# A change to a kernel

A Trainium2 kernel in Tile for eight cores. Each change is traced through the code before it is run; then its result is given, and at the end why.

## The inputs

From the reference program:

~~~python
D_MODEL = 4096
BATCH = 1
SEQ = 256
DEPTH = 1
D_MIX = D_MODEL
D_GLA = D_MIX // 2
D_S5 = D_MIX - D_GLA
GLA_HEADS = 4
GLA_DK_TOTAL = D_GLA // 2
GLA_DK = GLA_DK_TOTAL // GLA_HEADS
GLA_DV = D_GLA // GLA_HEADS
GLA_GATE_RANK = 16
GLA_GATE_TAU = 16.0
GLA_CHUNK = 64
S5_GROUP = 16
S5_GROUPS = D_S5 // S5_GROUP
S5_STATE = 64
S5_DT_MIN = 1e-3
S5_DT_MAX = 1e-1
DEEPNORM_ALPHA = (2.0 * DEPTH) ** 0.25
DEEPNORM_BETA = (8.0 * DEPTH) ** -0.25
NORM_EPS = 1e-5
SPLIT_IDX = (
    GLA_DK_TOTAL,
    2 * GLA_DK_TOTAL,
    2 * GLA_DK_TOTAL + D_GLA,
    2 * GLA_DK_TOTAL + D_GLA + GLA_GATE_RANK,
    2 * GLA_DK_TOTAL + 2 * D_GLA + GLA_GATE_RANK,
    2 * GLA_DK_TOTAL + 2 * D_GLA + GLA_GATE_RANK + D_S5,
)
D_IN = 2 * GLA_DK_TOTAL + 2 * D_GLA + GLA_GATE_RANK + 2 * D_S5
kernel_name = 'hymba_gla_s5_deepnorm_adaln'
_first_inputs = setup_float32
_narrow_inputs = setup_float32
~~~

The reference program's inputs, by name, type and shape, before any split over the cores:

~~~text
x: bfloat16 [1, 256, 4096]
c: bfloat16 [1, 4096]
w_ada: bfloat16 [1, 4096, 12288]
b_ada: bfloat16 [1, 12288]
w_in: bfloat16 [1, 4096, 10256]
w_gla_gate: bfloat16 [1, 16, 1024]
b_gla_gate: bfloat16 [1, 1024]
gla_norm_g: bfloat16 [1, 512]
s5_lambda_re: bfloat16 [1, 128, 64]
s5_lambda_im: bfloat16 [1, 128, 64]
s5_log_dt: bfloat16 [1, 128]
s5_b_re: bfloat16 [1, 128, 64, 16]
s5_b_im: bfloat16 [1, 128, 64, 16]
s5_c_re: bfloat16 [1, 128, 16, 64]
s5_c_im: bfloat16 [1, 128, 16, 64]
s5_d: bfloat16 [1, 2048]
w_glu: bfloat16 [1, 2048, 2048]
b_glu: bfloat16 [1, 2048]
w_out: bfloat16 [1, 4096, 4096]
ln_g: bfloat16 [1, 4096]
ln_b: bfloat16 [1, 4096]
~~~

## The kernel

This version passes the check below.

~~~python
import math
from concourse import mybir
import concourse.bass as bass
from concourse.libnrt import PhysicalAddress, get_dma_mask_from_physical
from concourse.replica_groups import logical_to_physical_core_id
BF = mybir.dt.bfloat16
F32 = mybir.dt.float32
ALU = mybir.AluOpType
ACT = mybir.ActivationFunctionType
ALL8 = ("core_a", "core_b", "hbm")
HEAD = ("core_a", "core_b")
ALPHA = 2.0 ** 0.25
EPS = 1e-5
TWO_PI = 2.0 * math.pi
C1 = 6.28125
C2 = TWO_PI - C1
MAGIC = 12582912.0
DEPTH = 4
def input_shard_spec():
    return {
        "x": (None, None, ALL8),
        "w_out": (None, None, ALL8),
        "w_glu": (None, None, ALL8),
        "b_glu": (None, ALL8),
        "ln_g": (None, ALL8),
        "ln_b": (None, ALL8),
        "s5_lambda_re": (None, ALL8, None),
        "s5_lambda_im": (None, ALL8, None),
        "s5_log_dt": (None, ALL8),
        "s5_b_re": (None, ALL8, None, None),
        "s5_b_im": (None, ALL8, None, None),
        "s5_c_re": (None, ALL8, None, None),
        "s5_c_im": (None, ALL8, None, None),
        "s5_d": (None, ALL8),
        "w_gla_gate": (None, None, HEAD),
        "b_gla_gate": (None, HEAD),
        "gla_norm_g": (None, "hbm"),
    }
def kernel(tc, ins, outs):
    nc = tc.nc
    V, S, G, PE, SP = nc.vector, nc.scalar, nc.gpsimd, nc.tensor, nc.sync
    pid = nc.partition_id()
    out = outs[0]
    from contextlib import ExitStack
    ET = mybir.EngineType
    with ExitStack() as es:
        sb = es.enter_context(tc.sbuf_pool(name="sb", bufs=1))
        wp = es.enter_context(tc.sbuf_pool(name="wp", bufs=14))
        ps = es.enter_context(tc.psum_pool(name="ps", bufs=1))
        pscr = es.enter_context(tc.psum_pool(name="pscr", bufs=2))
        def T(shape, dt, name):
            return sb.tile(shape, dt, name=name)
        def bank(tag, dt=F32):
            n = 512 if dt == F32 else 1024
            return ps.tile([128, n], dt, name="pb_" + tag, tag=tag)
        def scr(dt=F32):
            n = 512 if dt == F32 else 1024
            return pscr.tile([128, n], dt, name="scr_" + ("f" if dt == F32 else "b"), tag="scr")
        xT_all = T([128, 8, 1088], BF, "xT_all")
        modA = [T([128, 8, 2], F32, f"modA{j}") for j in range(4)]
        qk2 = T([128, 2, 512], BF, "qk2")
        y_all = T([128, 8, 2, 256], BF, "y_all")
        ss_all = T([128, 8, 2], F32, "ss_all")
        st_all = [T([128, 8, 6 + 6 * t], F32, f"st_all{t}") for t in range(2)]
        shared = [xT_all, *modA, qk2, y_all, ss_all, *st_all]
        xTf = xT_all[:]
        og_all = xTf[:, :, 0:512]
        os_all = xTf[:, :, 512:1024]
        og_v = og_all.rearrange("p r (a b) -> p r a b", a=2)
        os_v = os_all.rearrange("p r (a b) -> p r a b", a=2)
        yf = y_all[:].rearrange("p r a b -> p r (a b)")
        fin = [yf, og_all]
        NG = 4 + 10
        cc = es.enter_context(tc.collective(replica_groups=[list(range(8))],
                                            shared_outs=[t[:] for t in shared], sems=NG))
        sems = iter(cc.sems)
        es.enter_context(tc.manual_schedule(engines={ET.PE, ET.DVE, ET.Activation, ET.SP, ET.Pool}))
        def gather(dst, src_ap):
            sem = next(sems)
            inc = cc.remote_dma_broadcast_einops(dst, src_ap, remote_sem=sem, repeat="R p f -> S p R f")
            cc.wait_inc(sem, inc, acquire=[dst])
        def send(dst, src, sem, arm, to):
            node = arm.node_id_4
            dp = logical_to_physical_core_id(arm.logical - arm.logical % 8 + to, node)
            mask = get_dma_mask_from_physical(arm.pa.phys, dp)
            pa = PhysicalAddress.from_phys(dp)
            cc.remote_dma(dst, src, remote_sem=sem, pid=pa.pnc, routing_id=arm.pa.rid, dma_engine_mask=mask)
        def incoming(arm, frm):
            node = arm.node_id_4
            sp = logical_to_physical_core_id(arm.logical - arm.logical % 8 + frm, node)
            return get_dma_mask_from_physical(sp, arm.pa.phys).bit_count()
        def gather_to_0(dst, src):
            sem = next(sems)
            for arm in tc.SwitchCoreId([ET.Pool], n=512):
                rank = arm.logical % 8
                send(dst[:, rank, :], src, sem, arm, 0)
                if rank == 0:
                    cc.wait_inc(sem, sum(incoming(arm, q) for q in range(8)), acquire=[dst])
        loads = []
        def ld(o, i):
            h = o.shape[1] // 2
            ld1(o[:, 0:h, :], i[:, 0:h, :])
            ld1(o[:, h:2 * h, :], i[:, h:2 * h, :])
        def ld1(o, i):
            bi = SP.dma_start(out=o, in_=i)
            if len(loads) >= DEPTH:
                tc.add_manual_dep(bi.ins, loads[-DEPTH].ins.name,
                                  mybir.DependencyInfo(mybir.DependencyClass.Sync, mybir.DependencyReason.DATA),
                                  reason="throttle")
            loads.append(bi)
            return bi
        ones_f = T([128, 128], F32, "ones_f")
        V.memset(ones_f[:], 1.0)
        ident_f = T([128, 128], F32, "ident_f")
        G.affine_select(out=ident_f[:], in_=ones_f[:], pattern=[[-1, 128]], compare_op=ALU.is_equal, fill=0.0,
                        base=0, channel_multiplier=1)
        ident = T([128, 128], BF, "ident")
        V.tensor_copy(ident[:], ident_f[:])
        ones_b = T([128, 1], BF, "ones_b")
        V.memset(ones_b[:], 1.0)
        w_ada, w_in, b_ada = ins["w_ada"], ins["w_in"], ins["b_ada"]
        ada_rows = w_ada[0].rearrange("(p k) n -> p k n", p=128)
        def load_ada(j, q):
            off = (pid // 4) * 4096 + (pid % 4) * 256 + 1024 * j
            t = wp.tile([128, 8, 256], BF, name="w")
            ld(t[:], ada_rows[:, 8 * q:8 * q + 8, bass.ds(off, 256)])
            return t
        def load_win(j, off, n):
            t = wp.tile([128, 8, 256], BF, name="w")
            ld(t[:], w_in[0, 1024 * j:1024 * j + 1024, bass.ds(off, n)].rearrange("(k p) n -> p k n", p=128))
            return t
        OQK = (pid % 2) * 1024 + (pid // 2) * 256
        OV = 2048 + pid * 256
        OZG = 4112 + pid * 256
        OU = 4112 + 2048 + pid * 256
        OZS = 4112 + 4096 + pid * 256
        xN = T([128, 2, 512], BF, "xN")
        SP.dma_start(out=xN[:], in_=ins["x"][0].rearrange("(t p) d -> p t d", p=128))
        xTo = T([128, 1088], BF, "xTo")
        SP.dma_start(out=xTo[:, 1024:1088].rearrange("p (a n) -> p a n", a=4),
                     in_=w_in[0, bass.ds(pid * 512, 512), 4096:4112].rearrange("(a p) n -> p a n", p=128))
        warm = T([128, 2], F32, "warm")
        S.activation(warm[:, 0:1], ones_f[:, 0:1], ACT.Tanh)
        c_t = T([128, 32], BF, "c_t")
        SP.dma_start(out=c_t[:], in_=ins["c"][0].rearrange("(p k) -> p k", p=128))
        prm = T([8, 3, 128], BF, "prm")
        ldt8 = T([8, 2], BF, "ldt8")
        b_t = T([128, 2, 8, 16], BF, "b_t")
        cn = T([128, 2, 2, 64], BF, "cn")
        bad = T([1, 4, 256], BF, "bad")
        ada_w = {0: [load_ada(0, 0)]}
        S.dma_start(out=prm[:, 0, :], in_=ins["s5_lambda_re"][0].rearrange("(j e) p -> j (e p)", e=2))
        S.dma_start(out=prm[:, 1, :], in_=ins["s5_lambda_im"][0].rearrange("(j e) p -> j (e p)", e=2))
        S.dma_start(out=ldt8[:], in_=ins["s5_log_dt"][0].rearrange("(j e) -> j e", e=2))
        ada_w[0].append(load_ada(0, 1))
        S.dma_start(out=cn[:, 0], in_=ins["s5_c_re"][0].rearrange("(f g) h p -> (g h) f p", f=2))
        S.dma_start(out=cn[:, 1], in_=ins["s5_c_im"][0].rearrange("(f g) h p -> (g h) f p", f=2))
        ada_w[0].append(load_ada(0, 2))
        bsrc = b_ada[0].rearrange("(g j r n) -> g j r n", j=4, r=4, n=256)
        SP.dma_start(out=bad[:], in_=bsrc[bass.ds(pid // 4, 1), :, bass.ds(pid % 4, 1), :].rearrange("g j r n -> g j (r n)"))
        ada_w[0].append(load_ada(0, 3))
        SP.dma_start(out=b_t[:, 0], in_=ins["s5_b_re"][0].rearrange("(j e) p h -> (e p) j h", e=2))
        SP.dma_start(out=b_t[:, 1], in_=ins["s5_b_im"][0].rearrange("(j e) p h -> (e p) j h", e=2))
        win = {0: [load_win(0, OU, 256)]}
        col = T([128, 4, 2], BF, "col")
        for n, nm in enumerate(("s5_d", "b_glu", "b_gla_gate", "gla_norm_g")):
            SP.dma_start(out=col[:, n, :], in_=ins[nm][0].rearrange("(f q) -> q f", f=2))
        ada_w[1] = [load_ada(1, q) for q in range(4)]
        win[0] += [load_win(0, o, 256) for o in (OQK, OV, OZG)]
        mhalf = T([128, 2], F32, "mhalf")
        V.memset(mhalf[:], -0.5)
        mask = T([128, 128], F32, "mask")
        G.affine_select(out=mask[:], in_=ones_f[:], pattern=[[1, 128]], compare_op=ALU.is_ge, fill=0.0,
                        base=0, channel_multiplier=-1)
        V.memset(mask[0:64, 64:128], 0.0)
        m4 = T([128, 4], F32, "m4")
        V.memset(m4[:], 0.0)
        for j4 in range(4):
            V.memset(m4[32 * j4:32 * j4 + 32, j4:j4 + 1], 1.0)
        nvec = T([128, 32], F32, "nvec")
        G.iota(nvec[:], [[1, 32]], base=0, channel_multiplier=0, allow_small_or_imprecise_dtypes=True)
        seg = T([128, 8, 64], F32, "seg")
        V.memset(seg[:], 1.0)
        V.memset(seg[:, :, 0:1], 0.0)
        s5o = {}
        for nm, shape in (("CA", [128, 2, 8, 9, 32]), ("KT", [128, 2, 8, 128])):
            s5o[nm] = T(shape, BF, nm)
            G.memset(s5o[nm][:], 0.0)
        wgg = T([128, 256], BF, "wgg")
        G.memset(wgg[:], 0.0)
        glT = T([128, 256], BF, "glT")
        G.memset(glT[:], 0.0)
        s5o["W"] = T([128, 2, 2, 8, 128], BF, "W")
        def silu_parts(dst, z, tmp):
            S.activation(tmp, z, ACT.Tanh, scale=0.5)
            V.scalar_tensor_tensor(dst, tmp, 1.0, z, ALU.add, ALU.mult)
        ct = T([128, 32], F32, "ct")
        S.activation(ct[:], c_t[:], ACT.Tanh, scale=0.5)
        pt = scr(BF)
        ptv = pt[:].rearrange("p (a b) -> p a b", a=4)
        for i in range(4):
            for t in range(2):
                PE.transpose(ptv[:, i, 128 * t:128 * t + 128], xN[:, t, 128 * i:128 * i + 128], ident[:])
        V.tensor_copy(xTo[:, 0:1024], pt[:])
        gather(xTf, xTo[:])
        cf = T([128, 32], F32, "cf")
        V.tensor_scalar(cf[:], c_t[:], 0.5, None, ALU.mult)
        sc = T([128, 32], BF, "sc")
        V.scalar_tensor_tensor(sc[:], ct[:], 1.0, cf[:], ALU.add, ALU.mult)
        hT = T([128, 32, 256], BF, "hT")
        xTv = [xT_all[:, kt // 4, 256 * (kt % 4):256 * (kt % 4) + 256] for kt in range(32)]
        gw = [xT_all[:, kt // 4, 1024 + 16 * (kt % 4):1040 + 16 * (kt % 4)] for kt in range(32)]
        prep_cm = tc.sbuf_pool(name="prep", bufs=1)
        prep_pool = prep_cm.__enter__()
        prep = s5_prep(tc, nc, T, prep_pool, scr, dict(prm=prm, ldt8=ldt8, b_t=b_t, cn=cn, ident=ident, ident_f=ident_f,
                                                       nvec=nvec, col=col, out=s5o))
        def step(n=1):
            for _ in range(n):
                next(prep, None)
        def gemv(j):
            pm = bank("b5")
            first = True
            for ctile in range(2):
                PE.matmul(pm[:, ctile:ctile + 1], bad[:, j, 128 * ctile:128 * ctile + 128], ones_b[0:1, 0:1],
                          start=first, stop=False, skip_group_check=True)
                first = False
            for q in range(4):
                for k in range(8):
                    for ctile in range(2):
                        PE.matmul(pm[:, ctile:ctile + 1], ada_w[j][q][:, k, 128 * ctile:128 * ctile + 128],
                                  sc[:, 8 * q + k:8 * q + k + 1], start=False, stop=(q == 3 and k == 7),
                                  skip_group_check=True)
            ms = T([128, 2], F32, f"ms{j}")
            S.copy(ms[:], pm[:, 0:2])
            gather(modA[j][:], ms[:])
        def make_h(j):
            s1 = T([128, 8], F32, f"s1_{j}")
            V.tensor_scalar(s1[:], modA[j][:, 4:8, :].rearrange("p r c -> p (r c)"), 1.0, None, ALU.add)
            sh = modA[j][:, 0:4, :].rearrange("p r c -> p (r c)")
            for i in range(8):
                kt = 8 * j + i
                if i % 2 == 1:
                    S.activation(hT[:, kt, :], xTv[kt], ACT.Identity, scale=s1[:, i:i + 1], bias=sh[:, i:i + 1])
                else:
                    V.tensor_scalar(hT[:, kt, :], xTv[kt], s1[:, i:i + 1], sh[:, i:i + 1], ALU.mult, ALU.add)
        p_u = bank("b0")
        p_qk = bank("b1")
        p_v = bank("b2")
        p_g = bank("b3")
        p_zg = bank("b4")
        def acc_T(pb, w, j, ks=range(8)):
            pv = pb[:].rearrange("p (a b) -> p a b", a=2)
            for k in ks:
                kt = 8 * j + k
                for f in range(2):
                    PE.matmul(pv[:, f, :], w[:, k, 128 * f:128 * f + 128], hT[:, kt, :],
                              start=(kt == 0 and f == 0), stop=(kt == 31), skip_group_check=True)
        def acc_v(w, j):
            for k in range(8):
                kt = 8 * j + k
                for t in range(2):
                    PE.matmul(p_v[:, 256 * t:256 * t + 256], hT[:, kt, 128 * t:128 * t + 128], w[:, k, :],
                              start=(kt == 0 and t == 0), stop=(kt == 31), skip_group_check=True)
        def acc_g(j):
            for kt in range(8 * j, 8 * j + 8):
                i = 32 * (kt % 4)
                PE.matmul(p_g[i:i + 16, 0:256], gw[kt], hT[:, kt, :], start=(kt < 4), stop=(kt >= 28),
                          skip_group_check=True, tile_position=(0, i))
        step(4)
        gemv(0)
        step(1)
        make_h(0)
        step(1)
        for i in range(4):
            SP.dma_start(out=wgg[32 * i:32 * i + 16, :], in_=ins["w_gla_gate"][0])
        win[1] = [load_win(1, OU, 256)]
        ada_w[2] = [load_ada(2, q) for q in range(4)]
        win[1] += [load_win(1, o, 256) for o in (OQK, OV, OZG)]
        badg = T([1, 512], BF, "badg")
        SP.dma_start(out=badg[:], in_=b_ada[0:1, bass.ds(pid * 512 + 8192, 512)])
        win[2] = [load_win(2, OU, 256)]
        ada_w[3] = [load_ada(3, q) for q in range(4)]
        win[2] += [load_win(2, o, 256) for o in (OQK, OV, OZG)]
        lng = T([128, 512], BF, "lng")
        SP.dma_start(out=lng[:], in_=ins["ln_g"][0:1, :].to_broadcast([128, 512]))
        lnb = T([128, 512], BF, "lnb")
        SP.dma_start(out=lnb[:], in_=ins["ln_b"][0:1, :].to_broadcast([128, 512]))
        win[3] = [load_win(3, o, 256) for o in (OU, OQK, OV, OZG)]
        for j in range(3):
            wu, wqk, wv, wzg = win[j]
            acc_T(p_u, wu, j)
            acc_g(j)
            step()
            gemv(j + 1)
            acc_T(p_qk, wqk, j)
            step()
            acc_v(wv, j)
            step()
            make_h(j + 1)
            acc_T(p_zg, wzg, j)
            step()
        step(20)
        prep_cm.__exit__(None, None, None)
        s5 = s5o
        wzs = [load_win(j, OZS, 256) for j in range(4)]
        wgl = []
        for q in range(2):
            t = wp.tile([128, 8, 256], BF, name="w")
            ld(t[:], ins["w_glu"][0, 1024 * q:1024 * q + 1024, :].rearrange("(k p) n -> p k n", p=128))
            wgl.append(t)
        wo = []
        def load_wo(q):
            t = wp.tile([128, 8, 256], BF, name="w")
            tv = t[:].rearrange("p a b -> p (a b)").rearrange("p (a b) -> p a b", a=4)
            ld(tv, ins["w_out"][0, 512 * q:512 * q + 512, :].rearrange("(k p) n -> p k n", p=128))
            wo.append(tv)
        def load_gate(q):
            t = wp.tile([128, 8, 256], BF, name="w")
            tv = t[:].rearrange("p a b -> p (a b)").rearrange("p (a b) -> p a b", a=4)
            ld(tv, ada_rows[:, 4 * q:4 * q + 4, bass.ds(pid * 512 + 8192, 512)])
            return tv
        wgt = [load_gate(q) for q in range(8)]
        for q in range(8):
            load_wo(q)
        late = es.enter_context(tc.sbuf_pool(name="late", bufs=1))
        rot = es.enter_context(tc.sbuf_pool(name="rot", bufs=8))
        def T(shape, dt, name):
            return late.tile(shape, dt, name=name)
        def X(name, shape=(128, 512)):
            return rot.tile(list(shape), F32, name=name, tag="x")
        wu, wqk, wv, wzg = win[3]
        acc_g(3)
        for i in range(4):
            S.copy(glT[32 * i:32 * i + 16, :], p_g[32 * i:32 * i + 16, 0:256])
        S.activation(warm[:, 0:1], mhalf[:, 0:1], ACT.Softplus)
        nbg = T([128, 2], F32, "nbg")
        V.tensor_scalar(nbg[:], s5["colf"][:, 2, :], -1.0, None, ALU.mult)
        acc_T(p_u, wu, 3)
        uT = T([128, 2, 256], BF, "uT")
        uTf = uT[:].rearrange("p a b -> p (a b)")
        V.tensor_copy(uTf, p_u[:])
        uz = T([128, 4, 512], BF, "uz")
        for j4 in range(4):
            V.tensor_scalar(uz[:, j4, :], uTf, m4[:, j4:j4 + 1], None, ALU.mult)
        pl = scr()
        for d in range(2):
            PE.matmul(pl[:, 256 * d:256 * d + 256], wgg[:, 128 * d:128 * d + 128], glT[:], start=(d == 0), stop=True,
                      skip_group_check=True)
        la = X("la")
        for d in range(2):
            S.activation(la[:, 256 * d:256 * d + 256], pl[:, 256 * d:256 * d + 256], ACT.Softplus, scale=-1.0,
                         bias=nbg[:, d:d + 1])
        acc_T(p_qk, wqk, 3)
        qks = T([128, 512], BF, "qks")
        V.tensor_copy(qks[:], p_qk[:])
        qsem = next(sems)
        for arm in tc.SwitchCoreId([ET.Pool], n=512):
            rank = arm.logical % 8
            for to in (rank, rank ^ 1):
                send(qk2[:, rank % 2, :], qks[:], qsem, arm, to)
            cc.wait_inc(qsem, incoming(arm, rank) + incoming(arm, rank ^ 1), acquire=[qk2[:]])
        bc = X("bc", [128, 8, 64])
        bcf = bc[:].rearrange("p a b -> p (a b)")
        V.tensor_tensor_scan(bcf, seg[:].rearrange("p a b -> p (a b)"), la[:], 0.0, ALU.mult, ALU.add)
        bd = X("bd", [128, 8, 64])
        V.tensor_tensor(bd[:], bc[:, :, 63:64].to_broadcast([128, 8, 64]), bc[:], ALU.subtract)
        eb = T([128, 512], F32, "eb")
        ei = T([128, 512], F32, "ei")
        ee = T([128, 512], F32, "ee")
        el = T([128, 8], F32, "el")
        S.activation(ei[:], bcf, ACT.Exp, scale=1.0 / 16)
        S.activation(eb[:], bcf, ACT.Exp, scale=-1.0 / 16)
        S.activation(ee[:], bd[:].rearrange("p a b -> p (a b)"), ACT.Exp, scale=-1.0 / 16)
        S.activation(el[:], bc[:, :, 63], ACT.Exp, scale=-1.0 / 16)
        P = bank("b0")
        Pv = P[:].rearrange("p (r j c) -> p r j c", r=2, j=8)
        first = True
        for j in range(8):
            ft, j4 = j // 4, j % 4
            ur = uz[:, j4, 256 * ft:256 * ft + 256].rearrange("p (c s) -> p c s", s=8)
            for r in range(2):
                for s in range(8):
                    PE.matmul(Pv[:, r, j, :], s5["W"][:, ft, r, 7 - s, :], ur[:, :, s], start=first, stop=(s == 7),
                              skip_group_check=True)
                    first = False
        acc_v(wv, 3)
        vN = T([128, 2, 256], BF, "vN")
        S.copy(vN[:].rearrange("p a b -> p (a b)"), p_v[:])
        S.activation(warm[:, 1:2], el[:, 0:1], ACT.Gelu_apprx_tanh)
        Y = bank("b1")
        Yv = Y[:].rearrange("p (f c i) -> p f c i", f=2, c=32)
        uv = uT[:].rearrange("p f (c i) -> p f c i", i=8)
        first = True
        for ft in range(2):
            for tau in range(8):
                PE.matmul(Yv[:, ft, :, tau:8], s5["KT"][:, ft, tau, :], uv[:, ft, :, 0:8 - tau], start=first,
                          stop=False, skip_group_check=True)
                first = False
        cosb = s5["cosc"][:].unsqueeze(1).to_broadcast([128, 2, 256])
        Pf = P[:].rearrange("p (r n) -> p r n", r=2)
        t1 = X("s5t1", [128, 2, 256])
        t2 = X("s5t2", [128, 2, 256])
        sinc = s5["sinc"]
        V.tensor_tensor(t1[:], Pf, cosb, ALU.mult)
        V.tensor_tensor(t2[:, 0, :], Pf[:, 1, :], sinc[:], ALU.mult)
        V.tensor_tensor(t2[:, 1, :], Pf[:, 0, :], sinc[:], ALU.mult)
        V.tensor_tensor(t1[:, 0, :], t1[:, 0, :], t2[:, 0, :], ALU.add)
        V.tensor_tensor(t1[:, 1, :], t1[:, 1, :], t2[:, 1, :], ALU.subtract)
        R = X("s5R", [128, 2, 256])
        V.tensor_tensor_scan(R[:].rearrange("p r n -> p (r n)"), s5["dec"][:].rearrange("p r n -> p (r n)"),
                             t1[:].rearrange("p r n -> p (r n)"), 0.0, ALU.mult, ALU.add)
        t3 = X("s5t3", [128, 2, 256])
        V.tensor_tensor(t3[:], R[:], cosb, ALU.mult)
        V.tensor_tensor(t2[:, 0, :], R[:, 1, :], sinc[:], ALU.mult)
        V.tensor_tensor(t2[:, 1, :], R[:, 0, :], sinc[:], ALU.mult)
        St = T([128, 2, 8, 32], BF, "s5S")
        Sf = St[:].rearrange("p r j c -> p r (j c)")
        V.tensor_tensor(Sf[:, 0, :], t3[:, 0, :], t2[:, 0, :], ALU.subtract)
        V.tensor_tensor(Sf[:, 1, :], t3[:, 1, :], t2[:, 1, :], ALU.add)
        acc_T(p_zg, wzg, 3)
        p_zs = bank("b3")
        acc_T(p_zs, wzs[0], 0)
        for i in range(8):
            for j in range(8):
                ft, j4 = j // 4, j % 4
                for r in range(2):
                    PE.matmul(Yv[32 * j4:32 * j4 + 32, ft, 1:32, i], s5["CA"][:, r, j, i + 1, :], St[:, r, j, 0:31],
                              start=False, stop=(i == 7 and r == 1), skip_group_check=True,
                              tile_position=(0, 32 * j4))
        yT = T([128, 512], BF, "yT")
        S.activation(yT[:], Y[:], ACT.Gelu_apprx_tanh)
        gather(yf, yT[:])
        qd = T([128, 512], BF, "qd")
        ki = T([128, 512], BF, "ki")
        ke = T([128, 512], BF, "ke")
        V.tensor_tensor(ke[:], qk2[:, 1, :], ee[:], ALU.mult)
        V.tensor_tensor(ki[:], qk2[:, 1, :], ei[:], ALU.mult)
        V.scalar_tensor_tensor(qd[:], qk2[:, 0, :], 1.0 / 16, eb[:], ALU.mult, ALU.mult)
        pk = scr(BF)
        for t in range(2):
            for d in range(2):
                PE.transpose(pk[:, 256 * t + 128 * d:256 * t + 128 * d + 128], ke[:, 256 * d + 128 * t:256 * d + 128 * t + 128],
                             ident[:])
        keN = T([128, 2, 256], BF, "keN")
        S.copy(keN[:].rearrange("p a b -> p (a b)"), pk[:, 0:512])
        pa = scr()
        for t in range(2):
            for d in range(2):
                o = 256 * d + 128 * t
                PE.matmul(pa[:, 128 * t:128 * t + 128], ki[:, o:o + 128], qd[:, o:o + 128],
                          start=(t == 0 and d == 0), stop=(d == 1), skip_group_check=True)
        at = T([128, 2, 128], BF, "at")
        V.tensor_tensor(at[:], pa[:, 0:256].rearrange("p (t i) -> p t i", t=2),
                        mask[:].unsqueeze(1).to_broadcast([128, 2, 128]), ALU.mult)
        acc_T(p_zs, wzs[1], 1)
        tz = X("tz")
        zg = T([128, 512], F32, "zg")
        Sf32, Sb = [], []
        po = None
        for c in range(3):
            r0 = 64 * (c % 2)
            pU = scr()
            for d in range(2):
                PE.matmul(pU[:, 256 * d:256 * d + 256], keN[r0:r0 + 64, c // 2, 128 * d:128 * d + 128],
                          vN[r0:r0 + 64, c // 2, :], start=(d == 0), stop=True, skip_group_check=True)
            sf = T([128, 2, 256], F32, f"Sf{c}")
            sbb = T([128, 2, 256], BF, f"Sb{c}")
            if c == 0:
                V.tensor_copy(sf[:].rearrange("p a b -> p (a b)"), pU[:])
            else:
                for d in range(2):
                    V.scalar_tensor_tensor(sf[:, d, :], Sf32[-1][:, d, :], el[:, 4 * d + c:4 * d + c + 1],
                                           pU[:, 256 * d:256 * d + 256], ALU.mult, ALU.add)
            V.tensor_copy(sbb[:].rearrange("p a b -> p (a b)"), sf[:].rearrange("p a b -> p (a b)"))
            Sf32.append(sf)
            Sb.append(sbb)
            if c == 0:
                po = bank("b2")
                first = True
                for e in range(2):
                    for t in range(2):
                        PE.matmul(po[:, 256 * e + 128 * t:256 * e + 128 * t + 128], vN[:, t, 128 * e:128 * e + 128], at[:, t, :],
                                  start=first, stop=False, skip_group_check=True)
                        first = False
                S.activation(tz[:], p_zg[:], ACT.Tanh, scale=0.5)
                acc_T(p_zs, wzs[2], 2, range(0, 4))
            else:
                for e in range(2):
                    for d in range(2):
                        PE.matmul(po[:, 256 * e + 64 * c:256 * e + 64 * c + 64], Sb[c - 1][:, d, 128 * e:128 * e + 128],
                                  qd[:, 256 * d + 64 * c:256 * d + 64 * c + 64], start=False, stop=(d == 1),
                                  skip_group_check=True)
                acc_T(p_zs, wzs[1 + c], 1 + c, range(4, 8) if c == 1 else range(0, 4))
        V.scalar_tensor_tensor(zg[:], tz[:], 1.0, p_zg[:], ALU.add, ALU.mult)
        c = 3
        for e in range(2):
            for d in range(2):
                PE.matmul(po[:, 256 * e + 64 * c:256 * e + 64 * c + 64], Sb[c - 1][:, d, 128 * e:128 * e + 128],
                          qd[:, 256 * d + 64 * c:256 * d + 64 * c + 64], start=False, stop=(d == 1),
                          skip_group_check=True)
        osq = T([128, 512], BF, "osq")
        S.activation(osq[:], po[:], ACT.Square)
        acc_T(p_zs, wzs[3], 3, range(4, 8))
        pss = scr()
        first = True
        for t in range(2):
            for e in range(2):
                PE.matmul(pss[:, t:t + 1], osq[:, 256 * e + 128 * t:256 * e + 128 * t + 128], ones_b[:, 0:1],
                          start=first, stop=(e == 1), skip_group_check=True)
                first = False
        ssl = T([128, 2], F32, "ssl")
        V.tensor_copy(ssl[:], pss[:, 0:2])
        gather(ss_all[:], ssl[:])
        gnh = T([128, 2], F32, "gnh")
        V.tensor_scalar(gnh[:], s5["colf"][:, 3, :], 0.5, None, ALU.mult)
        og = X("og", [128, 2, 256])
        for e in range(2):
            V.scalar_tensor_tensor(og[:, e, :], zg[:, 256 * e:256 * e + 256], gnh[:, e:e + 1],
                                   po[:, 256 * e:256 * e + 256], ALU.mult, ALU.mult)
        zs = T([128, 512], F32, "zs")
        tz2 = X("tz2")
        silu_parts(zs[:], p_zs[:], tz2[:])
        pgt = bank("b5")
        def gate(qs):
            first = qs[0] == 0
            if first:
                for ctile in range(4):
                    PE.matmul(pgt[:, ctile:ctile + 1], badg[:, 128 * ctile:128 * ctile + 128], ones_b[0:1, 0:1],
                              start=first, stop=False, skip_group_check=True)
                    first = False
            for q in qs:
                for k in range(4):
                    for ctile in range(4):
                        PE.matmul(pgt[:, ctile:ctile + 1], wgt[q][:, k, 128 * ctile:128 * ctile + 128],
                                  sc[:, 4 * q + k:4 * q + k + 1], start=False, stop=(q == 7 and k == 3),
                                  skip_group_check=True)
        pgl = bank("b0")
        first = True
        for q in range(2):
            for k in range(8):
                kt = 8 * q + k
                for f in range(2):
                    PE.matmul(pgl[:, 256 * f:256 * f + 256], wgl[q][:, k, 128 * f:128 * f + 128],
                              y_all[:, kt // 2, kt % 2, :], start=first, stop=(kt == 15), skip_group_check=True)
                    first = False
        bgh = T([128, 2], F32, "bgh")
        V.tensor_scalar(bgh[:], s5["colf"][:, 1, :], 0.5, None, ALU.mult)
        gt = X("gt")
        for f in range(2):
            S.activation(gt[:, 256 * f:256 * f + 256], pgl[:, 256 * f:256 * f + 256], ACT.Tanh, scale=0.5,
                         bias=bgh[:, f:f + 1])
        ssh = T([128, 2, 2], F32, "ssh")
        V.tensor_copy(ssh[:], ss_all[:, bass.ds((pid // 2) * 2, 2), :])
        rs = T([128, 2], F32, "rs")
        V.tensor_tensor(rs[:], ssh[:, 0, :], ssh[:, 1, :], ALU.add)
        V.tensor_scalar(rs[:], rs[:], 1.0 / 512, EPS, ALU.mult, ALU.add)
        G.tensor_tensor(rs[:], rs[:], mhalf[:], ALU.pow)
        dg = T([128, 2, 128], F32, "dg")
        prs = scr()
        for t in range(2):
            V.tensor_scalar(dg[:, t, :], ident_f[:], rs[:, t:t + 1], None, ALU.mult)
            PE.matmul(prs[:, 128 * t:128 * t + 128], ones_f[:], dg[:, t, :], start=(t == 0), stop=True,
                      skip_group_check=True)
        ogb = T([128, 2, 256], BF, "ogb")
        V.tensor_tensor(ogb[:], og[:], prs[:, 0:256].unsqueeze(1).to_broadcast([128, 2, 256]), ALU.mult)
        gather(og_all, ogb[:].rearrange("p e t -> p (e t)"))
        V.scalar_tensor_tensor(gt[:], gt[:], 1.0, yT[:], ALU.add, ALU.mult)
        osb = T([128, 512], BF, "osb")
        V.scalar_tensor_tensor(osb[:], gt[:], 0.25, zs[:], ALU.mult, ALU.mult)
        gather(os_all, osb[:])
        gate(range(0, 4))
        pm = [bank("b2"), bank("b3")]
        def proj(kt, t, lo=0, n=512):
            src = og_v if kt < 16 else os_v
            k2 = kt % 16
            PE.matmul(pm[t][:, lo:lo + n], src[:, k2 // 2, k2 % 2, 128 * t:128 * t + 128], wo[kt // 4][:, kt % 4, lo:lo + n],
                      start=(kt == 0), stop=(kt == 31), skip_group_check=True)
        for kt in range(16):
            for t in range(2):
                proj(kt, t)
            if kt % 4 == 3:
                gate([4 + kt // 4])
        gc = T([128, 4], F32, "gc")
        V.tensor_copy(gc[:], pgt[:, 0:4])
        gdg = X("gdg", [128, 4, 128])
        for ctile in range(4):
            V.tensor_scalar(gdg[:, ctile, :], ident_f[:], gc[:, ctile:ctile + 1], None, ALU.mult)
        gb = T([128, 512], F32, "gb")
        r = [X("r0"), X("r1")]
        rg = [X("rg0"), X("rg1")]
        st = [T([128, 6 + 6 * t], F32, f"st{t}") for t in range(2)]
        lngn = X("lngn")
        V.tensor_scalar(lngn[:], lng[:], -1.0, None, ALU.mult)
        mv = T([128, 2, 2], F32, "mv")
        rstd = T([128, 2], F32, "rstd")
        yo = T([128, 2, 512], BF, "yo")
        def resid(t, lo, n, so):
            c = slice(lo, lo + n)
            V.tensor_tensor(r[t][:, c], pm[t][:, c], gb[:, c], ALU.mult)
            V.scalar_tensor_tensor(r[t][:, c], xN[:, t, c], ALPHA, r[t][:, c], ALU.mult, ALU.add)
            V.bn_stats(st[t][:, so:so + 6], r[t][:, c])
        def aggr(t):
            V.bn_aggr(mv[:, t, :], st_all[t][:].rearrange("p r s -> p (r s)"))
            V.tensor_scalar(rstd[:, t:t + 1], mv[:, t, 1:2], EPS, None, ALU.add)
            G.tensor_tensor(rstd[:, t:t + 1], rstd[:, t:t + 1], mhalf[:, 0:1], ALU.pow)
        def normed(t):
            V.scalar_tensor_tensor(rg[t][:], lngn[:], mv[:, t, 0:1], rg[t][:], ALU.mult, ALU.add)
            V.scalar_tensor_tensor(yo[:, t, :], rg[t][:], rstd[:, t:t + 1], lnb[:], ALU.mult, ALU.add)
            gather_to_0(fin[t], yo[:, t, :])
        for kt in range(16, 32):
            proj(kt, 0)
            if kt == 22:
                pgb = scr()
                for ctile in range(4):
                    PE.matmul(pgb[:, 128 * ctile:128 * ctile + 128], ones_f[:], gdg[:, ctile, :], start=(ctile == 0),
                              stop=True, skip_group_check=True)
                S.copy(gb[:], pgb[:])
        resid(0, 0, 512, 0)
        gather(st_all[0][:], st[0][:])
        for h in range(2):
            for kt in range(16, 32):
                proj(kt, 1, 256 * h, 256)
        V.tensor_tensor(rg[0][:], r[0][:], lng[:], ALU.mult)
        resid(1, 0, 256, 0)
        aggr(0)
        resid(1, 256, 256, 6)
        gather(st_all[1][:], st[1][:])
        normed(0)
        V.tensor_tensor(rg[1][:], r[1][:], lng[:], ALU.mult)
        aggr(1)
        normed(1)
        for t in range(2):
            SP.dma_start(out=out[0, 128 * t:128 * t + 128, :].rearrange("p (r n) -> p r n", r=8), in_=fin[t])
def s5_prep(tc, nc, T_out, prep, scr, a):
    def T(shape, dt, name):
        return prep.tile(shape, dt, name=name)
    V, S, G, PE = nc.vector, nc.scalar, nc.gpsimd, nc.tensor
    ident, ident_f, nvec, o = a["ident"], a["ident_f"], a["nvec"], a["out"]
    prm, ldt8, b_t, cn = a["prm"], a["ldt8"], a["b_t"], a["cn"]
    BAs = [prep.tile([128, 8, 4, 2, 16], BF, name=f"BA{i}") for i in range(4)]
    for t in BAs:
        G.memset(t[:], 0.0)
    V.tensor_copy(prm[:, 2, :].rearrange("p (e q) -> p e q", e=2), ldt8[:].unsqueeze(2).to_broadcast([8, 2, 64]))
    pp = scr(BF)
    for n in range(3):
        PE.transpose(pp[:, 8 * n:8 * n + 8], prm[:, n, :], ident[0:8, 0:8])
    pr = T([128, 3, 8], F32, "pr")
    V.tensor_copy(pr[:].rearrange("p a b -> p (a b)"), pp[:, 0:24])
    lr, li = pr[:, 0, :], pr[:, 1, :]
    dt = T([128, 8], F32, "dt")
    S.activation(dt[:], pr[:, 2, :], ACT.Exp)
    zr = T([128, 8], F32, "zr")
    zi = T([128, 8], F32, "zi")
    V.tensor_tensor(zr[:], lr, dt[:], ALU.mult)
    V.tensor_tensor(zi[:], li, dt[:], ALU.mult)
    def reduce_angle(dst, x, k, shift):
        if shift:
            V.tensor_scalar(dst, x, shift, None, ALU.add)
            x = dst
        V.tensor_scalar(k, x, 1.0 / TWO_PI, MAGIC, ALU.mult, ALU.add)
        V.tensor_scalar(k, k, MAGIC, None, ALU.subtract)
        V.scalar_tensor_tensor(dst, k, -C1, x, ALU.mult, ALU.add)
        V.scalar_tensor_tensor(dst, k, -C2, dst, ALU.mult, ALU.add)
        V.tensor_scalar(dst, dst, 3.1415925, -3.1415925, ALU.min, ALU.max)
    yield
    k8 = T([128, 8], F32, "k8")
    r1 = T([128, 8], F32, "r1")
    reduce_angle(r1[:], zi[:], k8[:], 0.0)
    ph = T([128, 8], F32, "ph")
    V.tensor_scalar(ph[:], r1[:], 8.0, None, ALU.mult)
    reduce_angle(ph[:], ph[:], k8[:], 0.0)
    N1 = 72
    ang = T([128, N1 + 256], F32, "ang")
    nb = nvec[:, 0:9].unsqueeze(1).to_broadcast([128, 8, 9])
    cb = nvec[:, 0:32].unsqueeze(1).to_broadcast([128, 8, 32])
    V.tensor_tensor(ang[:, 0:N1].rearrange("p (j n) -> p j n", j=8), r1[:].unsqueeze(2).to_broadcast([128, 8, 9]), nb, ALU.mult)
    V.tensor_tensor(ang[:, N1:N1 + 256].rearrange("p (j n) -> p j n", j=8), ph[:].unsqueeze(2).to_broadcast([128, 8, 32]),
                    cb, ALU.mult)
    kk = T([128, N1 + 256], F32, "kk")
    sn = T_out([128, N1 + 256], F32, "sn")
    cs = T_out([128, N1 + 256], F32, "cs")
    reduce_angle(sn[:], ang[:], kk[:], 0.0)
    yield
    reduce_angle(cs[:], ang[:], kk[:], math.pi / 2)
    mg = T([128, 8, 9], F32, "mg")
    V.tensor_tensor(mg[:], zr[:].unsqueeze(2).to_broadcast([128, 8, 9]), nb, ALU.mult)
    S.activation(mg[:], mg[:], ACT.Exp)
    yield
    S.activation(sn[:], sn[:], ACT.Sin)
    S.activation(cs[:], cs[:], ACT.Sin)
    o["cosc"], o["sinc"] = _View(cs[:, N1:N1 + 256]), _View(sn[:, N1:N1 + 256])
    al = T([128, 8, 9], F32, "al")
    be = T([128, 8, 9], F32, "be")
    V.tensor_tensor(al[:], mg[:], cs[:, 0:N1].rearrange("p (j n) -> p j n", j=8), ALU.mult)
    V.tensor_tensor(be[:], mg[:], sn[:, 0:N1].rearrange("p (j n) -> p j n", j=8), ALU.mult)
    dec = T_out([128, 2, 8, 32], F32, "dec")
    V.tensor_copy(dec[:].rearrange("p r j c -> p r j c"),
                  mg[:, :, 8:9].unsqueeze(1).to_broadcast([128, 2, 8, 32]))
    V.memset(dec[:].rearrange("p r j c -> p (r j) c")[:, :, 0:1], 0.0)
    o["dec"] = _View(dec[:].rearrange("p r j c -> p r (j c)"))
    cd = T([128, 4, 2, 64], BF, "cd")
    V.tensor_copy(cd[:], cn[:].rearrange("p a b c -> p (a b) c").unsqueeze(2).to_broadcast([128, 4, 2, 64]))
    yield
    pc = scr(BF)
    for n in range(4):
        PE.transpose(pc[:, 128 * n:128 * n + 128], cd[:, n].rearrange("p a b -> p (a b)"), ident[:])
    Cc = T([128, 16, 16], F32, "Cc")
    pcv = pc[:, 0:512].rearrange("p (n e h) -> p n e h", n=16, e=2)
    for e in range(2):
        V.tensor_copy(Cc[64 * e:64 * e + 64], pcv[64 * e:64 * e + 64, :, e, :])
    Cn = T([128, 16, 16], F32, "Cn")
    V.tensor_scalar(Cn[:], Cc[:], -1.0, None, ALU.mult)
    nr = T([128, 8], F32, "nr")
    V.tensor_scalar(nr[:], al[:, :, 1], 1.0, None, ALU.subtract)
    ni = be[:, :, 1]
    den = T([128, 8], F32, "den")
    tA = T([128, 8], F32, "tA")
    V.tensor_tensor(den[:], lr, lr, ALU.mult)
    V.tensor_tensor(tA[:], li, li, ALU.mult)
    V.tensor_tensor(den[:], den[:], tA[:], ALU.add)
    V.reciprocal(den[:], den[:])
    f = T([128, 2, 8], F32, "f")
    V.tensor_tensor(f[:, 0, :], nr[:], lr, ALU.mult)
    V.tensor_tensor(tA[:], ni, li, ALU.mult)
    V.tensor_tensor(f[:, 0, :], f[:, 0, :], tA[:], ALU.add)
    V.tensor_tensor(f[:, 0, :], f[:, 0, :], den[:], ALU.mult)
    V.tensor_tensor(f[:, 1, :], ni, lr, ALU.mult)
    V.tensor_tensor(tA[:], nr[:], li, ALU.mult)
    V.tensor_tensor(f[:, 1, :], f[:, 1, :], tA[:], ALU.subtract)
    V.tensor_tensor(f[:, 1, :], f[:, 1, :], den[:], ALU.mult)
    yield
    colf = T_out([128, 4, 2], F32, "colf")
    V.tensor_copy(colf[:], a["col"][:])
    o["colf"] = colf
    frb = f[:, 0, :].unsqueeze(2).to_broadcast([128, 8, 16])
    fib = f[:, 1, :].unsqueeze(2).to_broadcast([128, 8, 16])
    bb = T([128, 2, 8, 16], F32, "bb")
    tB = T([128, 8, 16], F32, "tB")
    V.tensor_tensor(bb[:, 0], b_t[:, 0], frb, ALU.mult)
    V.tensor_tensor(tB[:], b_t[:, 1], fib, ALU.mult)
    V.tensor_tensor(bb[:, 0], bb[:, 0], tB[:], ALU.subtract)
    V.tensor_tensor(bb[:, 1], b_t[:, 1], frb, ALU.mult)
    V.tensor_tensor(tB[:], b_t[:, 0], fib, ALU.mult)
    V.tensor_tensor(bb[:, 1], bb[:, 1], tB[:], ALU.add)
    B2b = T([128, 16, 2, 16], BF, "B2b")
    V.memset(B2b[:], 0.0)
    bbv = bb[:].rearrange("p r j h -> p (r j) h")
    for e in range(2):
        V.tensor_copy(B2b[64 * e:64 * e + 64, :, e, :], bbv[64 * e:64 * e + 64])
    B2f = B2b[:].rearrange("p n e h -> p n (e h)")
    CA, KT, W = o["CA"], o["KT"], o["W"]
    sh8 = [128, 4, 8, 16]
    pend = None
    for ft in range(2):
        js = slice(4 * ft, 4 * ft + 4)
        ab = al[:, js, 0:8].unsqueeze(3).to_broadcast(sh8)
        bb_ = be[:, js, 0:8].unsqueeze(3).to_broadcast(sh8)
        bre = bb[:, 0, js, :].unsqueeze(2).to_broadcast(sh8)
        bim = bb[:, 1, js, :].unsqueeze(2).to_broadcast(sh8)
        for r, (x, y, op) in enumerate(((bre, bim, ALU.subtract), (bim, bre, ALU.add))):
            yield
            u1 = prep.tile(sh8, F32, name="u1")
            u2 = prep.tile(sh8, F32, name="u2")
            V.tensor_tensor(u1[:], x, ab, ALU.mult)
            V.tensor_tensor(u2[:], y, bb_, ALU.mult)
            BA = BAs[2 * ft + r]
            for e in range(2):
                q = slice(64 * e, 64 * e + 64)
                V.tensor_tensor(BA[q, :, :, e, :].rearrange("p n j h -> p j n h"), u1[q], u2[q], op)
            if pend is not None:
                pend()
            def pend(ft=ft, r=r, BA=BA):
                pw = scr(BF)
                for n in range(8):
                    PE.transpose(pw[:, 128 * n:128 * n + 128], BA[:, n].rearrange("p j e h -> p (j e h)"), ident[:])
                S.copy(W[:, ft, r].rearrange("p n q -> p (n q)"), pw[:])
    sh9 = [128, 4, 9, 16]
    for ft in range(2):
        js = slice(4 * ft, 4 * ft + 4)
        ab = al[:, js, :].unsqueeze(3).to_broadcast(sh9)
        bb_ = be[:, js, :].unsqueeze(3).to_broadcast(sh9)
        cre, cnre = Cc[:, 4 * ft:4 * ft + 4, :], Cn[:, 4 * ft:4 * ft + 4, :]
        cnim = Cn[:, 8 + 4 * ft:8 + 4 * ft + 4, :]
        for r, (x, y) in enumerate(((cre, cnim), (cnim, cnre))):
            yield
            u1 = prep.tile(sh9, F32, name="v1")
            u2 = prep.tile(sh9, F32, name="v2")
            V.tensor_tensor(u1[:], x.unsqueeze(2).to_broadcast(sh9), ab, ALU.mult)
            V.tensor_tensor(u2[:], y.unsqueeze(2).to_broadcast(sh9), bb_, ALU.mult)
            for e in range(2):
                q = slice(64 * e, 64 * e + 64)
                V.tensor_tensor(CA[q, r, js, :, 16 * e:16 * e + 16], u1[q], u2[q], ALU.add)
            if pend is not None:
                pend()
                pend = None
    yield
    pk = scr()
    for j in range(8):
        ft, j4 = j // 4, j % 4
        for r in range(2):
            PE.matmul(pk[32 * j4:32 * j4 + 32, 256 * ft:256 * ft + 256], B2f[:, 8 * r + j, :],
                      CA[:, r, j, 0:8, :].rearrange("p n h -> p (n h)"), start=(ft == 0 and r == 0), stop=(r == 1),
                      skip_group_check=True, tile_position=(0, 32 * j4))
    for j4 in range(4):
        S.copy(KT[32 * j4:32 * j4 + 32, :, :, 32 * j4:32 * j4 + 32],
               pk[32 * j4:32 * j4 + 32, :].rearrange("p (f t h) -> p f t h", f=2, t=8))
    for ft in range(2):
        V.scalar_tensor_tensor(KT[:, ft, 0, :], ident_f[:], colf[:, 0, ft:ft + 1], KT[:, ft, 0, :], ALU.mult, ALU.add)
class _View:
    def __init__(self, ap):
        self.ap = ap
    def __getitem__(self, key):
        if key == slice(None):
            return self.ap
        return self.ap[key]
~~~

## The check

Each version is built for the chip and then run in the instruction-level simulator with its race detector on. The run must end, and the outputs must be finite and agree with the reference within bounds. A version can fail by a data race, a semaphore race, a deadlock, NaN or inf, wrong values, a read of memory that it has not written, or a refusal by the build. The simulator fills memory that was never written with NaN and refuses most reads of bytes that still belong to an earlier tile. Tile gives a tile its slot at its first write; tiles of one tag take their slots in the order in which the code first writes them, while other ready work may be reordered; a deadlock over slots is found when the kernel is built.

## Change 1, to the kernel above

~~~diff
--- before.py
+++ after.py
@@ -75,10 +75,10 @@
                                             shared_outs=[t[:] for t in shared], sems=NG))
         sems = iter(cc.sems)
         es.enter_context(tc.manual_schedule(engines={ET.PE, ET.DVE, ET.Activation, ET.SP, ET.Pool}))
-        def gather(dst, src_ap):
+        def gather(dst, src_ap, also=()):
             sem = next(sems)
             inc = cc.remote_dma_broadcast_einops(dst, src_ap, remote_sem=sem, repeat="R p f -> S p R f")
-            cc.wait_inc(sem, inc, acquire=[dst])
+            cc.wait_inc(sem, inc, acquire=[dst, *also])
         def send(dst, src, sem, arm, to):
             node = arm.node_id_4
             dp = logical_to_physical_core_id(arm.logical - arm.logical % 8 + to, node)
@@ -167,7 +167,7 @@
             SP.dma_start(out=col[:, n, :], in_=ins[nm][0].rearrange("(f q) -> q f", f=2))
         ada_w[1] = [load_ada(1, q) for q in range(4)]
         win[0] += [load_win(0, o, 256) for o in (OQK, OV, OZG)]
-        mhalf = T([128, 2], F32, "mhalf")
+        mhalf = T([128, 8], F32, "mhalf")
         V.memset(mhalf[:], -0.5)
         mask = T([128, 128], F32, "mask")
         G.affine_select(out=mask[:], in_=ones_f[:], pattern=[[1, 128]], compare_op=ALU.is_ge, fill=0.0,
@@ -429,7 +429,7 @@
                               tile_position=(0, 32 * j4))
         yT = T([128, 512], BF, "yT")
         S.activation(yT[:], Y[:], ACT.Gelu_apprx_tanh)
-        gather(yf, yT[:])
+        gather(yf, yT[:], also=[og_all])
         qd = T([128, 512], BF, "qd")
         ki = T([128, 512], BF, "ki")
         ke = T([128, 512], BF, "ke")
@@ -513,10 +513,11 @@
         gather(ss_all[:], ssl[:])
         gnh = T([128, 2], F32, "gnh")
         V.tensor_scalar(gnh[:], s5["colf"][:, 3, :], 0.5, None, ALU.mult)
-        og = X("og", [128, 2, 256])
+        ogb = T([128, 2, 256], BF, "ogb")
         for e in range(2):
-            V.scalar_tensor_tensor(og[:, e, :], zg[:, 256 * e:256 * e + 256], gnh[:, e:e + 1],
+            V.scalar_tensor_tensor(ogb[:, e, :], zg[:, 256 * e:256 * e + 256], gnh[:, e:e + 1],
                                    po[:, 256 * e:256 * e + 256], ALU.mult, ALU.mult)
+        gather(og_all, ogb[:].rearrange("p e t -> p (e t)"))
         zs = T([128, 512], F32, "zs")
         tz2 = X("tz2")
         silu_parts(zs[:], p_zs[:], tz2[:])
@@ -549,43 +550,51 @@
         for f in range(2):
             S.activation(gt[:, 256 * f:256 * f + 256], pgl[:, 256 * f:256 * f + 256], ACT.Tanh, scale=0.5,
                          bias=bgh[:, f:f + 1])
-        ssh = T([128, 2, 2], F32, "ssh")
-        V.tensor_copy(ssh[:], ss_all[:, bass.ds((pid // 2) * 2, 2), :])
-        rs = T([128, 2], F32, "rs")
-        V.tensor_tensor(rs[:], ssh[:, 0, :], ssh[:, 1, :], ALU.add)
-        V.tensor_scalar(rs[:], rs[:], 1.0 / 512, EPS, ALU.mult, ALU.add)
-        G.tensor_tensor(rs[:], rs[:], mhalf[:], ALU.pow)
-        dg = T([128, 2, 128], F32, "dg")
-        prs = scr()
-        for t in range(2):
-            V.tensor_scalar(dg[:, t, :], ident_f[:], rs[:, t:t + 1], None, ALU.mult)
-            PE.matmul(prs[:, 128 * t:128 * t + 128], ones_f[:], dg[:, t, :], start=(t == 0), stop=True,
-                      skip_group_check=True)
-        ogb = T([128, 2, 256], BF, "ogb")
-        V.tensor_tensor(ogb[:], og[:], prs[:, 0:256].unsqueeze(1).to_broadcast([128, 2, 256]), ALU.mult)
-        gather(og_all, ogb[:].rearrange("p e t -> p (e t)"))
         V.scalar_tensor_tensor(gt[:], gt[:], 1.0, yT[:], ALU.add, ALU.mult)
         osb = T([128, 512], BF, "osb")
         V.scalar_tensor_tensor(osb[:], gt[:], 0.25, zs[:], ALU.mult, ALU.mult)
         gather(os_all, osb[:])
+        rs = T([128, 4, 2], F32, "rs")
+        ssp = ss_all[:].rearrange("p (h b) t -> p h b t", b=2)
+        V.tensor_tensor(rs[:], ssp[:, :, 0, :], ssp[:, :, 1, :], ALU.add)
+        V.tensor_scalar(rs[:], rs[:], 1.0 / 512, EPS, ALU.mult, ALU.add)
+        G.tensor_tensor(rs[:].rearrange("p h t -> p (h t)"), rs[:].rearrange("p h t -> p (h t)"), mhalf[:], ALU.pow)
         gate(range(0, 4))
-        pm = [bank("b2"), bank("b3")]
-        def proj(kt, t, lo=0, n=512):
+        def proj(pm, kt, t, start, stop, lo=0, n=512):
             src = og_v if kt < 16 else os_v
             k2 = kt % 16
-            PE.matmul(pm[t][:, lo:lo + n], src[:, k2 // 2, k2 % 2, 128 * t:128 * t + 128], wo[kt // 4][:, kt % 4, lo:lo + n],
-                      start=(kt == 0), stop=(kt == 31), skip_group_check=True)
-        for kt in range(16):
+            PE.matmul(pm[:, lo:lo + n], src[:, k2 // 2, k2 % 2, 128 * t:128 * t + 128], wo[kt // 4][:, kt % 4, lo:lo + n],
+                      start=start, stop=stop, skip_group_check=True)
+        acc = [T([128, 512], F32, f"acc{t}") for t in range(2)]
+        heads = (("b1", "b4"), ("b2", "b0"))
+        for h in range(4):
             for t in range(2):
-                proj(kt, t)
-            if kt % 4 == 3:
-                gate([4 + kt // 4])
+                ph = bank(heads[h % 2][t])
+                for kt in range(4 * h, 4 * h + 4):
+                    proj(ph, kt, t, kt == 4 * h, kt == 4 * h + 3)
+                if h == 0:
+                    V.tensor_scalar(acc[t][:], ph[:], rs[:, h, t:t + 1], None, ALU.mult)
+                else:
+                    V.scalar_tensor_tensor(acc[t][:], ph[:], rs[:, h, t:t + 1], acc[t][:], ALU.mult, ALU.add)
+            gate([4 + h])
         gc = T([128, 4], F32, "gc")
         V.tensor_copy(gc[:], pgt[:, 0:4])
         gdg = X("gdg", [128, 4, 128])
         for ctile in range(4):
             V.tensor_scalar(gdg[:, ctile, :], ident_f[:], gc[:, ctile:ctile + 1], None, ALU.mult)
         gb = T([128, 512], F32, "gb")
+        pm = [bank("b3"), bank("b1")]
+        for kt in range(16, 20):
+            for t in range(2):
+                proj(pm[t], kt, t, kt == 16, False)
+        pgb = scr()
+        for ctile in range(4):
+            PE.matmul(pgb[:, 128 * ctile:128 * ctile + 128], ones_f[:], gdg[:, ctile, :], start=(ctile == 0),
+                      stop=True, skip_group_check=True)
+        S.copy(gb[:], pgb[:])
+        for t in range(2):
+            V.tensor_tensor(acc[t][:], acc[t][:], gb[:], ALU.mult)
+            V.scalar_tensor_tensor(acc[t][:], xN[:, t, :], ALPHA, acc[t][:], ALU.mult, ALU.add)
         r = [X("r0"), X("r1")]
         rg = [X("rg0"), X("rg1")]
         st = [T([128, 6 + 6 * t], F32, f"st{t}") for t in range(2)]
@@ -597,7 +606,7 @@
         def resid(t, lo, n, so):
             c = slice(lo, lo + n)
             V.tensor_tensor(r[t][:, c], pm[t][:, c], gb[:, c], ALU.mult)
-            V.scalar_tensor_tensor(r[t][:, c], xN[:, t, c], ALPHA, r[t][:, c], ALU.mult, ALU.add)
+            V.tensor_tensor(r[t][:, c], r[t][:, c], acc[t][:, c], ALU.add)
             V.bn_stats(st[t][:, so:so + 6], r[t][:, c])
         def aggr(t):
             V.bn_aggr(mv[:, t, :], st_all[t][:].rearrange("p r s -> p (r s)"))
@@ -607,30 +616,25 @@
             V.scalar_tensor_tensor(rg[t][:], lngn[:], mv[:, t, 0:1], rg[t][:], ALU.mult, ALU.add)
             V.scalar_tensor_tensor(yo[:, t, :], rg[t][:], rstd[:, t:t + 1], lnb[:], ALU.mult, ALU.add)
             gather_to_0(fin[t], yo[:, t, :])
-        for kt in range(16, 32):
-            proj(kt, 0)
-            if kt == 22:
-                pgb = scr()
-                for ctile in range(4):
-                    PE.matmul(pgb[:, 128 * ctile:128 * ctile + 128], ones_f[:], gdg[:, ctile, :], start=(ctile == 0),
-                              stop=True, skip_group_check=True)
-                S.copy(gb[:], pgb[:])
+        for kt in range(20, 32):
+            proj(pm[0], kt, 0, False, kt == 31)
         resid(0, 0, 512, 0)
         gather(st_all[0][:], st[0][:])
         for h in range(2):
-            for kt in range(16, 32):
-                proj(kt, 1, 256 * h, 256)
+            for kt in range(20, 32):
+                proj(pm[1], kt, 1, False, kt == 31, 256 * h, 256)
         V.tensor_tensor(rg[0][:], r[0][:], lng[:], ALU.mult)
+        aggr(0)
         resid(1, 0, 256, 0)
-        aggr(0)
         resid(1, 256, 256, 6)
         gather(st_all[1][:], st[1][:])
         normed(0)
         V.tensor_tensor(rg[1][:], r[1][:], lng[:], ALU.mult)
         aggr(1)
         normed(1)
-        for t in range(2):
-            SP.dma_start(out=out[0, 128 * t:128 * t + 128, :].rearrange("p (r n) -> p r n", r=8), in_=fin[t])
+        with tc.If(pid < 1):
+            for t in range(2):
+                SP.dma_start(out=out[0, 128 * t:128 * t + 128, :].rearrange("p (r n) -> p r n", r=8), in_=fin[t])
 def s5_prep(tc, nc, T_out, prep, scr, a):
     def T(shape, dt, name):
         return prep.tile(shape, dt, name=name)
~~~

### Trace

1. The hunks in order.
   - `gather` gains `also`, appended to the `acquire` list.
   - `mhalf` grows from [128,2] to [128,8].
   - The yf gather acquires `og_all` as well.
   - `og` (rot tag "x") goes; `ogb` (late) is written from `zg`, `gnh`, `po` and gathered at once, unnormalised.
   - `ssh`, `dg`, `prs` (a scr bank) and the old multiply go; `rs` becomes [128,4,2], computed after the os gather.
   - `proj` takes its PSUM tile as an argument; four heads use b1/b4 and b2/b0, scaled into `acc[t]`.
   - `pm` is now b3 and b1; `pgb` moves up; `acc` absorbs gate and residual; `resid` adds `acc`.
   - Loops start at kt 20; `aggr(0)` moves up; the output DMAs go under `tc.If(pid < 1)`.

2. Remote write into `og_all`. It is `xTf[:, :, 0:512]`, which `make_h` reads on every core. Formerly the send depended on `ss_all` through `prs`. Could a core now overwrite a peer's xT?
   - The yf wait lists `og_all` in `acquire`, so the og gather, which names the same dst, follows that wait.
   - The yf wait needs `yT` from all eight peers. A peer's `yT` comes from `Y`, which reads `uT`, which copies `p_u` after kt 31, and `p_u` consumes all 32 `hT` tiles. Each `hT[:, kt]` was written by the very instruction that read `xTv[kt]`.
   - So every peer's xT reads precede its yT send. `gw` sits at columns 1024 and up, outside the slice. Closed by `also=[og_all]`.

3. Does `os_all` (columns 512 to 1023) keep its order? `osb` needs `gt`, which needs `pgl`, which reads `y_all` after the yf wait. The chain is intact.

4. Semaphores. Calls of `next(sems)`: xT 1, modA 4, q 1, yf 1, ss 1, og 1, os 1, st 2, fin 2, total 14. `NG = 4 + 10` is 14, and each gather has its own. The new order is the same on all cores, so no increment can meet another wait.

5. Does Pool's sequence close a loop? The code order is yf, ss, og, os, then the pow on `rs`. The og send needs `ogb` (DVE from `po`, `zg`, `gnh`), none of which waits for og. The os send needs `osb`, which depends on y_all and `zs`. The pow follows. DVE's `acc` waits for that pow and PE's h=2 waits for `acc` of h=0, but nothing in front of the pow needs either. No cycle; every core sends before it waits.

6. Head arithmetic. For h=0, kt 0..3 gives k2//2 = 0,0,1,1: ranks 0 and 1. For h=2, kt 8..11: ranks 4,5. For h=3, kt 12..15: ranks 6,7. `ssp` splits ranks as (h b), so rs[:, h, t] sums ranks 2h and 2h+1, as the old `(pid // 2) * 2` slice did for its own pair. Tokens lie on partitions in `pss` (osq is the stationary operand) and in `ph`, so the [128,1] scalar is aligned. RMS scaling is per token and head, so it commutes with the product by `wo`. `gnh` stays per channel. bf16 rounding is relative, so delaying the scale adds no order of error.

7. PSUM banks.
   - b1: Y (read by yT), h0 t0, h2 t0, `pm[1]`. b4: `p_zg` (read by `tz`, `zg`), h0 t1, h2 t1. b2: `po` (read by `osq`, `ogb`), h1, h3. b0: `pgl` (read by `gt`), h1 t1, h3 t1. b3: `p_zs` (read by `tz2`, `zs`), then `pm[0]`.
   - PE writes these in code order, and each predecessor's last reader is earlier work. b5 keeps `pgt`. The scr tag loses `prs`; `pgb` takes a slot after `pss`.
   - Start flags: each head starts at kt = 4h and stops at 4h+3. `pm[t]` starts only at kt 16 over all 512 columns; halves of kt 20..31 pass start False and accumulate where bits are set. The Trainium skill's PSUM page says a first matmul clears the whole 2 KiB bank, and here no second one does so.
   - `resid(1, 0, 256, 0)` is coded after both halves' matmuls in the same bank, so bank-level ordering keeps DVE's read behind PE's writes.

8. Gate. `gate(range(0, 4))` opens `pgt`; gate([4+h]) runs q = 4..7, the last stopping at q 7, k 3. `gc` follows. `pgb` needs `gdg`, which DVE makes after the last `acc`; PE reaches it after kt 16..19, which need os. From PE, DVE's predecessors need only work already issued. Closed.

9. Final sum. `acc` = sum·gb + ALPHA·xN, and `r` = pm·gb + acc: the same value as before. Operands: `ph` is the only PSUM input of its `scalar_tensor_tensor`; GpSimd's pow takes two [128,8] SBUF views, and `mhalf` is filled by its memset. `aggr(0)` before `resid(1, …)` makes DVE wait for st_all[0], whose sends are already queued everywhere; its Pool pow precedes the st_all[1] send without needing it.

10. Slots. Tag "x" now has 16 tiles: la, bc, bd, s5t1, s5t2, s5R, s5t3, tz, then tz2, gt, gdg, lngn, r0, rg0, r1, rg1. The first eight all finish before the ninth to sixteenth need them. In wp, wo0 reuses a wzs-era slot; wo6 and wo7 reuse wgt0 and wgt1, consumed by gate(0..3) before the heads. No wait loop.

11. Space, bytes per partition. sb about 87862; wp 14·4096 = 57344; late before about 41648; rot 16384: 203238. The change adds 4096 (acc) and 48, drops 1024 (dg) and 16: about 206342. Against about 208 KiB, over 6 KiB remain, enough for the small tiles' padding.

12. Reuse of `fin`. `fin[1]` is `og_all` on core 0; a sender needs st_all[1], which includes core 0's `st[1]`, which needs `acc[1]` and hence its last og matmul; PE matmuls complete in order. `fin[0]` is yf, read by `pgl` long before.

13. Output. Formerly cores 1 to 7 stored a `fin` that `gather_to_0` never filled for them, since every core sends to rank 0 alone, so their stores were not the result that passed. Now they store nothing. `pid < 1` is a register value against a constant, and the DMAs follow rank 0's acquire of `fin[t]`. How the check treats an unwritten `out` on other cores is not printed.

14. No fault follows from the printed lines. The riskiest new access is the early remote write into `og_all`, closed by `gather(yf, yT[:], also=[og_all])`. The residue is the unseen handling of the conditional store. The forecast is that the version passes.

Verdict before the run: it passes the check (chance of passing: 80 in 100).

### Result

The version passed the check.

## Why change 1 passed

A near version failed with a data race:

~~~text
concourse.bass_interp.WorkerRaceCondition: Worker process crashed during simulation: 1 (exit code 1), 2 (exit code 1), 3 (exit code 1), 4 (exit code 1), 5 (exit code 1), 6 (exit code 1)
Worker 1 raised bass_rust.RaceCondition: Multi-core race on xT_all_113: prior op issued by core 0, current op issued by core 6 (detected on core 0)
WRITE(xT_all_113) without proper synchronization with prior op READ(xT_all_113) which is core 0 DVE instruction #126, but this WRITE is only synchronized with core 0 DVE instructions through #122.
[cut]
~~~

From that version to this one:

~~~diff
--- before.py
+++ after.py
@@ -76,8 +76,8 @@
         sems = iter(cc.sems)
         es.enter_context(tc.manual_schedule(engines={ET.PE, ET.DVE, ET.Activation, ET.SP, ET.Pool}))
-        def gather(dst, src_ap):
+        def gather(dst, src_ap, also=()):
             sem = next(sems)
             inc = cc.remote_dma_broadcast_einops(dst, src_ap, remote_sem=sem, repeat="R p f -> S p R f")
-            cc.wait_inc(sem, inc, acquire=[dst])
+            cc.wait_inc(sem, inc, acquire=[dst, *also])
         def send(dst, src, sem, arm, to):
             node = arm.node_id_4
@@ -430,5 +430,5 @@
         yT = T([128, 512], BF, "yT")
         S.activation(yT[:], Y[:], ACT.Gelu_apprx_tanh)
-        gather(yf, yT[:])
+        gather(yf, yT[:], also=[og_all])
         qd = T([128, 512], BF, "qd")
         ki = T([128, 512], BF, "ki")
~~~

The risk lies in `gather(og_all, ogb[:].rearrange("p e t -> p (e t)"))`. It pushes into `xTf[:, :, 0:512]`, bytes that `make_h` reads on every peer.

In the starting kernel `ogb` read `prs`, which came from `ss_all`, so the push followed a count from all eight cores. The change makes `ogb` from `zg`, `gnh` and `po`, which carry no count from all eight cores sent after their last `xTv` reads.

The rule comes from the tools' source: `cc.wait_inc`, as this kernel calls it, executes nothing by itself. This core's later accesses of the buffers in `acquire=` wait.

With `also=[og_all]` the og push waits for all peers' `yT`. Each `yT` follows `Y`, `uT` and `p_u` through kt 31, hence every `hT` tile and its `xTv[kt]` read.

The near version lacked that argument, and the two differ only there. Its message names `xT_all_113`: core 6's write was ordered after core 0's DVE only through #122, and the unordered read is #126. Counted from 1 in code order, DVE #122 is the last add into `CA` and #126 is the `V.tensor_scalar` of `make_h(3)` for kt 24. That instruction reads rank 6's columns 0 to 255, which lie in the slice that core 6's og push writes.

`gather(os_all, osb[:])` has its own cover, since `osb` reads `pgl` and so `y_all`. The pass shows the order in the simulator; the chip is not run.

The trace in hindsight. The forecast was right. Step 2 decided it: it named the lost `prs` dependency and closed the push with `also=[og_all]`, which the near version's race confirms. One number is false: step 11, "late before about 41648"; the listed late tiles add to 41672, so the new total is 206366, not "about 206342", and about 6,500 bytes remain. The conclusion about space stands. Step 13 left open how an unwritten `out` on cores 1 to 7 is treated; the pass settles that the check accepts the conditional store.

To carry over. When a change removes a data dependency in front of a remote push into a reused buffer, check that the push still follows a wait covering every peer's last read of that buffer, for example through its data or because that wait names the buffer in `acquire=`.
